# A change to a kernel

A Trainium2 kernel in Tile. Each change is traced through the code before it is run; then its result is given, and at the end why.

## The inputs

From the reference program:

~~~python
D_MODEL = 1024
BATCH = 1
SEQ = 1024
DEPTH = 1
DEC_BATCH = 8
DEC_SEQ = 16
PAST_LEN = 512
CHUNK = 64
N_META = 16
Q_BLOCK = 128
EPS = 1e-6
NEG = -1e30
FOX_HEADS = 8
FOX_HEAD_DIM = 64
FOX_W = FOX_HEADS * FOX_HEAD_DIM
FOX_SCALE = 1.0 / math.sqrt(FOX_HEAD_DIM)
MLA_HEADS = 8
MLA_NOPE = 64
MLA_ROPE = 32
MLA_V = 64
MLA_QK = MLA_NOPE + MLA_ROPE
MLA_Q_LORA = 384
MLA_KV_LORA = 256
MLA_SCALE = 1.0 / math.sqrt(MLA_QK)
ROPE_BASE = 10000.0
D_FF = 2816
CONV_W = 3
OFF_FK = FOX_W
OFF_FV = 2 * FOX_W
OFF_FF = 3 * FOX_W
OFF_CQ = OFF_FF + FOX_HEADS
OFF_CKV = OFF_CQ + MLA_Q_LORA
OFF_KR = OFF_CKV + MLA_KV_LORA
OFF_GATE = OFF_KR + MLA_ROPE
IN_WIDTH = OFF_GATE + 2 * D_MODEL
kernel_name = 'fox_mla_gated_hybrid_stream_step'
_drawn_inputs = setup_inputs
def setup_inputs(seed: int = 0) -> dict:
    key = jax.random.key(seed)
    ks = jax.random.split(key, 32)
    nrm = lambda k, shape, s=1.0: jax.random.normal(k, shape, jnp.float32) * s
    gain = lambda k, shape: 1.0 + 0.1 * jax.random.normal(k, shape, jnp.float32)
    return {
        'x_prompt': nrm(ks[0], (BATCH, SEQ, D_MODEL)),
        'x_sample': nrm(ks[1], (DEC_BATCH, DEC_SEQ, D_MODEL)),
        'cache_fox_k': nrm(ks[2], (DEPTH, DEC_BATCH, PAST_LEN, FOX_HEADS, FOX_HEAD_DIM)),
        'cache_fox_v': nrm(ks[3], (DEPTH, DEC_BATCH, PAST_LEN, FOX_HEADS, FOX_HEAD_DIM)),
        'cache_fox_logf': jax.nn.log_sigmoid(4.0 + nrm(ks[4], (DEPTH, DEC_BATCH, PAST_LEN, FOX_HEADS))),
        'cache_mla_ckv': nrm(ks[5], (DEPTH, DEC_BATCH, PAST_LEN, MLA_KV_LORA)),
        'cache_mla_krope': nrm(ks[6], (DEPTH, DEC_BATCH, PAST_LEN, MLA_ROPE)),
        'state_ffn_conv': nrm(ks[7], (DEPTH, DEC_BATCH, CONV_W - 1, 2 * D_FF)),
        'meta_tokens': nrm(ks[8], (N_META, D_MODEL)),
        'norm_mix_g': gain(ks[9], (DEPTH, D_MODEL)),
        'w_in': nrm(ks[10], (DEPTH, D_MODEL, IN_WIDTH), D_MODEL ** -0.5),
        'b_forget': 4.0 + nrm(ks[11], (DEPTH, FOX_HEADS)),
        'mla_q_norm_g': gain(ks[12], (DEPTH, MLA_Q_LORA)),
        'w_uq': nrm(ks[13], (DEPTH, MLA_Q_LORA, MLA_HEADS * MLA_QK), MLA_Q_LORA ** -0.5),
        'mla_kv_norm_g': gain(ks[14], (DEPTH, MLA_KV_LORA)),
        'w_ukv': nrm(ks[15], (DEPTH, MLA_KV_LORA, MLA_HEADS * (MLA_NOPE + MLA_V)), MLA_KV_LORA ** -0.5),
        'w_o_fox': nrm(ks[16], (DEPTH, FOX_W, D_MODEL), FOX_W ** -0.5),
        'w_o_mla': nrm(ks[17], (DEPTH, MLA_HEADS * MLA_V, D_MODEL), (MLA_HEADS * MLA_V) ** -0.5),
        'w_out': nrm(ks[18], (DEPTH, D_MODEL, D_MODEL), D_MODEL ** -0.5),
        'norm_ffn_g': gain(ks[19], (DEPTH, D_MODEL)),
        'w_up': nrm(ks[20], (DEPTH, D_MODEL, 2 * D_FF), D_MODEL ** -0.5),
        'conv_w': nrm(ks[21], (DEPTH, CONV_W, 2 * D_FF), CONV_W ** -0.5),
        'conv_b': nrm(ks[22], (DEPTH, 2 * D_FF), 0.02),
        'w_down': nrm(ks[23], (DEPTH, D_FF, D_MODEL), D_FF ** -0.5),
        'norm_final_g': gain(ks[24], (D_MODEL,)),
    }
def setup_inputs(seed=0):
    import zlib
    import numpy as np
    out = dict(_drawn_inputs(seed))
    spreads = {}
    factors = {'cache_fox_logf': 4.769, 'mla_q_norm_g': 8.0, 'conv_b': 3.939}
    for name, (base, spread) in spreads.items():
        noise = np.random.default_rng([zlib.crc32(name.encode()), seed]).standard_normal(out[name].shape)
        drawn = base * np.exp(spread * noise) if base else spread * noise
        out[name] = __import__('jax').numpy.asarray(drawn.astype(out[name].dtype))
    for name, factor in factors.items():
        out[name] = (out[name] * factor).astype(out[name].dtype)
    return out
~~~

## The kernel

This version passes the check below. Parts that the changes do not touch are left out, as marked.

~~~python
import math
from contextlib import ExitStack
import numpy as np
import concourse.bacc as bacc
import concourse.bass as bass
import concourse.tile as tile
from concourse import mybir
from concourse.bass_utils import run_bass_kernel_spmd
F32 = mybir.dt.float32
F32R = mybir.dt.float32r
BF16 = mybir.dt.bfloat16
AF = mybir.ActivationFunctionType
# ... lines 13 to 16 left out
P = 128
D = 1024
KT = 8
NSMP = 128
NMETA = 16
NS = NSMP + NMETA
NF_ = 1024
NT = NS + NF_
NP = NMETA + NF_
PAST = 512
NK = PAST + 16
H = 8
DFF = 2816
# ... lines 30 to 35 left out
SM = 1
FW, FL = 1.5, 1.6
SORD = (1, 3, 0, 2)
SPANS = [(0, 304), (304, 608), (608, 912), (912, 1168)]
# ... lines 40 to 49 left out
        self.last = ins.ins.name
        return ins
    def matmul(self, *args, **kw):
        return self._put(self.eng.matmul(*args, **kw))
    def transpose(self, *args, **kw):
        return self._put(self.eng.transpose(*args, **kw))
def build(ctx, nc, tc, a):
# ... lines 57 to 61 left out
    def dma(o, i):
        sync.dma_start(o, i)
    def store(o, i):
        STORE.dma_start(o, i)
    STORE = sync
    def f(x):
        return x.bitcast(F32)
    dr = ctx.enter_context(tc.tile_pool(name="dr", bufs=1, space=DRAM))
    def scratch(name, shape):
        return dr.tile(shape, F32, name=name)
# ... lines 72 to 79 stand in the diff
    MQS, MRS = scratch("MQS", [512, NS]), scratch("MRS", [2, P, NS])
    MKH, MKL = scratch("MKH", [512, NP]), scratch("MKL", [512, NP])
    KRH, KRL = scratch("KRH", [32, NP]), scratch("KRL", [32, NP])
    KRS = scratch("KRS", [96, NS])
    CS, CTS = scratch("CS", [256, NS]), scratch("CTS", [NS, 256])
    FPR = scratch("FPR", [H, NP])
    LF, ZS = scratch("LF", [H, NT]), scratch("ZS", [H, NT])
    FSM = scratch("FSM", [64, NK])
    GL = scratch("GL", [16, P, NT])
    OFX, OML = scratch("OFX", [512, NT]), scratch("OML", [512, NT])
    YA = scratch("YA", [KT, P, NT])
    HR = scratch("HR", [KT, P, NT])
    psp = ctx.enter_context(tc.tile_pool(name="psp", bufs=1, space=PSUM))
# ... lines 93 to 103 left out
    def sbank():
        return bank("S", NB["S"], "sb")
    def tbank():
        return bank("T", NB["T"], "tb")
    def obank():
        return bank("O", NB["O"], "ob")
    cp = ctx.enter_context(tc.tile_pool(name="cp", bufs=1, side="left"))
    wp = ctx.enter_context(tc.tile_pool(name="wp", bufs=2, side="left"))
    def const(name, shape):
        t = cp.tile(shape, F32, name="c_" + name)
        dma(t, a[name])
        return t
# ... lines 116 to 118 left out
    def load_w(src, n, pl=None, bufs=None, eng=None, parts=1, between=None):
        pl = pl or wp
# ... lines 121 to 123 left out
        for i in range(parts):
            sl = slice(i * n // parts, (i + 1) * n // parts)
# ... lines 126 to 132 left out
        pe.matmul(ps, wh, xh, start=first, stop=False)
        pe.matmul(ps, wh, xl, start=False, stop=False)
        pe.matmul(ps, wl, xh, start=False, stop=last)
    def at(x, k):
        return x[k] if isinstance(x, list) else x[:, k]
    def dense(ps, w, m, xh, xl, kts, c0, c1, off=0, mst=P):
        wh, wl = w
        for k in range(kts):
            sl = slice(off + k * mst, off + k * mst + m)
# ... lines 142 to 156 left out
    def rsqrt(out, ps, inv, v, y, t, scale=1.0, pin=lambda i: i, between=()):
        act.activation(y, ps, AF.Ln, bias=epst, scale=inv)
        pin(dve.tensor_scalar(v, ps, inv, EPS, ALU.mult, ALU.add))
        act.activation(y, y, AF.Exp, scale=-0.5)
        for go in between:
# ... lines 162 to 169 left out
    def rstd(out, ps, n, inv, tp, scale=1.0):
# ... lines 171 to 175 left out
    with tc.tile_pool(name="rn", bufs=1, side="right") as rn:
# ... lines 177 to 204 left out
        ones = const("ones", [P, P])
        w0.append(load_w(a["w_a"][15], 1024, rn, 1))
        ident = const("ident", [P, P])
        gl0 = [rn.tile([P, NT], F32, name=f"gl0_{m}") for m in range(NG0)]
        for ci, (c0, c1) in enumerate(CHUNKS):
            bks = []
            for m in range(NG0):
                ps = nbank()[:, :c1 - c0]
                dense(ps, w0[m], P, xh, xl, KT, c0, c1)
                bks.append(ps)
            stats(ci, xcs[ci])
            if ci < 2:
                xcs.append(xprep(ci + 1))
            for m in range(NG0):
                dve.tensor_tensor(gl0[m][:, c0:c1], bks[m], rb[:, c0:c1], ALU.mult)
        for m in range(NG0):
            store(GL[m], gl0[m])
    toks = [(0, P), (P, NMETA)] + [(NS + P * j, P) for j in range(8)]
# ... lines 223 to 236 stand in the diff
    def row(name):
        return r1.tile([P, NT], F32, tag="row", bufs=2, name=name)
    def rowr(name, tag):
        return r1.tile([P, NT], F32R, tag=tag, bufs=2, name=name)
    def split(src, hi, lo, eng=None):
        act.activation(hi, src, AF.Copy)
        (eng or dve).tensor_tensor(lo, src, f(hi), ALU.subtract)
    def proj(wsrc, out, scale=None):
        w = load_w(wsrc, 1024)
        for c0, c1 in CHUNKS:
            ps = nbank()[:, :c1 - c0]
            dense(ps, w, P, xh, xl, KT, c0, c1)
            if scale is None:
                dve.tensor_tensor(out[:, c0:c1], ps, rb[:, c0:c1], ALU.mult)
# ... lines 251 to 260 stand in the diff
        store(a["o_fk"][rows, :], kf)
        store(KS[rows, :], kf[:, :NS])
        hi, lo = rowr("khi", "hi"), rowr("klo", "lo")
        split(kf[:, NSMP:], hi[:, NSMP:], lo[:, NSMP:])
        store(KFH[rows, :], f(hi[:, NSMP:]))
        store(KFL[rows, :], f(lo[:, NSMP:]))
    def fq_tile(i):
        qf = proj(a["w_a"][9 + i], row("qf"), -0.125)
        rows = slice(i * P, (i + 1) * P)
        store(QS[rows, :], qf[:, :NS])
        hi, lo = rowr("qhi", "hi"), rowr("qlo", "lo")
        split(qf[:, NS:], hi[:, NS:], lo[:, NS:])
        store(QH[rows, :], f(hi[:, NS:]))
        store(QL[rows, :], f(lo[:, NS:]))
    def fv_tile(i):
        vf = proj(a["w_v"][i], row("vf"))
        rows = slice(i * P, (i + 1) * P)
        store(a["o_fv"][rows, :], vf)
        tb = tbank()
        pe.transpose(tb[:, 0:P], vf[:, 0:P], ident)
        pe.transpose(tb[0:16, P:2 * P], vf[:, P:NS], ident)
        vs = rv.tile([P, 2, P], F32, tag="vs", bufs=2, name="vs")
        vmt = rv.tile([16, 2, 2, 64], F32R, tag="vmt", bufs=2, name="vmt")
        act.activation(vs[:, 0], tb[:, 0:P], AF.Copy)
        act.activation(vs[0:16, 1], tb[0:16, P:2 * P], AF.Copy)
        split(vs[0:16, 1].rearrange("p (h d) -> p h d", h=2), vmt[:, :, 0, :], vmt[:, :, 1, :])
# ... lines 287 to 293 stand in the diff
                t0 = NS + P * (4 * jq + jj)
                pe.transpose(tb[:, jj * P:(jj + 1) * P], vf[:, t0:t0 + P], ident)
# ... lines 296 to 302 stand in the diff
            act.activation(ssq, src, AF.Square)
        else:
            sq = row("sqr")
            act.activation(sq, src, AF.Square)
            pool.tensor_tensor(ssq, ssq, sq, ALU.add)
    with tc.tile_pool(name="rq", bufs=1, side="right") as rq:
# ... lines 309 to 323 left out
        for c0, c1 in CHUNKS:
# ... lines 325 to 333 left out
        for i in range(4):
# ... lines 335 to 341 left out
            rows = slice(i * P, (i + 1) * P)
# ... lines 343 to 351 left out
        for c0, c1 in CHUNKS:
# ... lines 353 to 372 left out
    with tc.tile_pool(name="rk", bufs=1, side="right") as rk:
# ... lines 374 to 381 left out
        for c0, c1 in CHUNKS:
# ... lines 383 to 386 left out
        cl = rk.tile([P, 2, NT], F32R, name="cl")
# ... lines 388 to 393 left out
        for t0, tn in ((0, P), (P, NMETA)):
# ... lines 395 to 401 left out
        for i in range(4):
            hi, lo = rowr("mkh", "hi"), rowr("mkl", "lo")
            for c0, c1 in ((NSMP, 390), (390, 780), (780, 1168)):
                ps = nbank()[:, :c1 - c0]
                dense(ps, w, P, ch, cl, 2, c0, c1, off=256 * i)
                split(ps, hi[:, c0:c1], lo[:, c0:c1])
            store(MKH[i * P:(i + 1) * P, :], f(hi[:, NSMP:]))
            store(MKL[i * P:(i + 1) * P, :], f(lo[:, NSMP:]))
        wuh, wul = load_w(a["w_uv"], 1024)
        for j, (t0, tn) in enumerate(toks[1:]):
            ps = nbank()
            for k in range(2):
                ks = slice(k * 512, (k + 1) * 512)
                th, tl = ch[:, k, t0:t0 + tn], cl[:, k, t0:t0 + tn]
                pe.matmul(ps[:tn], th, wuh[:, ks], start=(k == 0), stop=False)
                pe.matmul(ps[:tn], tl, wuh[:, ks], start=False, stop=False)
                pe.matmul(ps[:tn], th, wul[:, ks], start=False, stop=(k == 1))
            vhl = rk.tile([P, H, 2, 64], F32R, tag="vhl", bufs=2, name="vhm")
# ... lines 420 to 429 stand in the diff
        dma(wr, a["w_misc"])
        split(wr, wc[:, :, 0:64], wc[:, :, 64:128])
        trk = rm.tile([64, NT], F32, name="trk")
        dma(trk, a["ropek"])
        dve.tensor_tensor(trk, trk, rb[0:64], ALU.mult)
        kr = rm.tile([40, NT], F32, name="kr")
        kt2 = rm.tile([64, NT], F32, name="kt2")
        for c0, c1 in CHUNKS:
# ... lines 438 to 470 left out
        act.activation(e, e, AF.Exp, scale=-1.0)
        dve.tensor_scalar(d_, e, 2.0, None, ALU.add)
        dve.reciprocal(d_, d_)
# ... lines 474 to 476 left out
        for q in (15, 13, 11, 9, 7, 5, 3):
            dve.scalar_tensor_tensor(d_, d_, 1.0 / q, s2, ALU.add, ALU.mult)
        dve.scalar_tensor_tensor(d_, d_, 1.0, e, ALU.add, ALU.mult)
        dve.tensor_scalar(zz, zz, 0.0, None, ALU.min)
        dve.scalar_tensor_tensor(zz, d_, -2.0, zz, ALU.mult, ALU.add)
        store(a["o_lf"], zz)
        store(LF.rearrange("h (r t) -> (h r) t", r=16), zz)
        nl = rm.tile([H, NP], F32, name="nl")
        no = rm.tile([H, NP], F32, name="no")
# ... lines 486 to 491 stand in the diff
        for b in range(8):
            dma(ls[8 * b:8 * b + 8, PAST:], LF[:, 16 * b:16 * b + 16])
        dve.tensor_tensor_scan(lso, ones[0:64, 0:1].to_broadcast([64, NK]), ls, 0.0, ALU.mult, ALU.add)
        store(FSM, lso)
        fv_tile(2)
        fv_tile(3)
    rs1.close()
    fill = []
    credit = [0.0]
    def slices(cost):
        credit[0] += cost
        out = []
        while fill and credit[0] >= fill[0][0]:
            c, fn = fill.pop(0)
            credit[0] -= c
            out.append(fn)
        return out
    def filler(cost, pin=False):
        for fn in slices(cost):
            if pin:
                pe.pin()
            fn()
            if pin:
                pe.pin()
# ... lines 516 to 526 left out
    def dense_part(ps, w, x_h, x_l, kts, c0, c1, ks):
        for k in ks:
            sl = slice(k * P, (k + 1) * P)
            mm3(ps, w[0][:, sl], w[1][:, sl], x_h[k][:, c0:c1], x_l[k][:, c0:c1], k == 0, k == kts - 1)
    def gate_slice(m, ci, st, ks):
        def go():
            c0, c1 = CHUNKS[ci]
            if ks[0] == 0:
                if ci == 0:
                    next_w(st)
                st["ps"] = mmbank()[:, :c1 - c0]
            dense_part(st["ps"], st["w"], xh, xl, KT, c0, c1, ks)
            if ks[-1] == KT - 1:
                flush_gates()
                g = gst.tile([P, 390], F32, tag="g", bufs=4, name="gl")
                dve.tensor_tensor(g[:, :c1 - c0], st["ps"], rb[:, c0:c1], ALU.mult)
                late.append((GL[m, :, c0:c1], g[:, :c1 - c0]))
        return go
    late = []
    def flush_gates():
        while late:
            ins = sync.dma_start(*late.pop(0))
            tc.add_manual_dep(ins.ins, pe.last, mybir.DependencyInfo(mybir.DependencyClass.NoSync,
                                                                    mybir.DependencyReason.DATA), reason="late store")
    ofh, ofl, ya = [], [], []
    def ya_prep(k, ci):
        def go():
            c0, c1 = CHUNKS[ci]
            if ci == 0:
                ofh.append(big(f"ofh{k}"))
                ofl.append(big(f"ofl{k}"))
            g = gst.tile([P, 390], F32, tag="g", bufs=4, name="oraw")
            dma(g[:, :c1 - c0], OFX[k * P:(k + 1) * P, c0:c1])
            split(g[:, :c1 - c0], ofh[k][:, c0:c1], ofl[k][:, c0:c1])
        return go
    def ya_slice(m, ci, st, ks):
        def go():
            c0, c1 = CHUNKS[ci]
            if ks[0] == 0:
                if ci == 0:
                    next_w(st)
                    ya.append(big(f"ya{m}", F32))
                st["ps"] = mmbank()[:, :c1 - c0]
            dense_part(st["ps"], st["w"], ofh, ofl, 4, c0, c1, ks)
            if ks[-1] == 3:
                act.activation(ya[m][:, c0:c1], st["ps"], AF.Copy)
        return go
    for m in range(NG0, 16):
        st = {}
# ... lines 576 to 578 left out
    def softmax_tail(S, n, m, tp):
        rs = tp.tile([P, 1], F32, tag="rs", bufs=4, name="rs")
        ri = tp.tile([P, 1], F32, tag="ri", bufs=4, name="ri")
# ... lines 582 to 584 left out
    def mintile(tp):
        return tp.tile([P, 1], F32, tag="mx", bufs=8, name="mx")
    def evac_min(S, ps, bias, c0, c1, prev, tp):
        m = mintile(tp)
        dve.tensor_tensor_reduce(out=S[:, c0:c1], in0=ps, in1=bias, scale=1.0,
                                 scalar=(3.0e38 if prev is None else prev),
                                 op0=ALU.add, op1=ALU.min, accum_out=m)
        return m
    def p_transposes(S, meta, tp):
        if not meta:
            tb = tbank()
            for j in range(4):
                pe.transpose(tb[:, j * P:(j + 1) * P], S[:, j * P:(j + 1) * P], ident)
            pt = tp.tile([P, 512], F32, tag="pt", bufs=2, name="pt")
            act.activation(pt, tb, AF.Copy)
        else:
            pt = None
        o = 0 if meta else PAST
        tb = tbank()
# ... lines 604 to 609 left out
    with tc.tile_pool(name="sf", bufs=2, side="right") as sf:
# ... lines 611 to 641 left out
            S = sf.tile([P, n], F32, tag="S", bufs=3, name="Ss", padded_shape=[P, NK])
# ... lines 643 to 707 left out
    with tc.tile_pool(name="sm", bufs=2, side="right") as sm:
# ... lines 709 to 735 left out
        def mla_front(s):
# ... lines 737 to 759 left out
            S = sm.tile([P, n], F32, tag="S", bufs=3, name="Sm", padded_shape=[P, NK])
# ... lines 761 to 769 left out
        def mla_tr(st):
            s, S, cn, cr = st
            return (s, cn, cr) + p_transposes(S, s == 8, sm)
        def mla_pv(st):
            s, cn, cr, pt, pn = st
            meta = s == 8
            ts_ = slice(16 * s, 16 * s + 16)
            ob = obank()
            for t in range(2):
                o = ob[:, t * P:(t + 1) * P]
                cs = slice(t * P, (t + 1) * P)
# ... lines 781 to 797 left out
        osm = sm.tile([P, 4, NS], F32, tag="qn", bufs=1, name="osm", padded_shape=[P, H, NS])
        filler(FW, True)
        for p in range(4):
            ps = sbank()[:, :NS]
            for t in range(2):
                for hh in range(2):
                    c0 = t * 512 + p * P + 64 * hh
                    pe.matmul(ps[64 * hh:64 * hh + 64], wuvr[:, c0:c0 + 64], oab[:, t, 2 * p + hh, :],
                              start=(t == 0), stop=(t == 1))
            act.activation(osm[:, p, :], ps, AF.Copy)
        dma(OML.rearrange("(p f) t -> f p t", f=P)[:, :, :NS], osm)
    l3 = ExitStack()
    lp3 = l3.enter_context(tc.tile_pool(name="lp3", bufs=1, side="left"))
# ... lines 811 to 1047 stand in the diff
    pa.close()
    zh, zl = [], []
    with tc.tile_pool(name="mg", bufs=3, side="right") as mg:
        oh = mg.tile([P, 4, NT], F32R, bufs=1, name="oh")
        ol = mg.tile([P, 4, NT], F32R, bufs=1, name="ol")
        for c0, c1 in CHUNKS:
            for k in range(4):
                if k < 3:
                    r_ = gst.tile([P, 390], F32, tag="g", bufs=4, name="oraw")[:, :c1 - c0]
                    dma(r_, OML[k * P:(k + 1) * P, c0:c1])
                else:
                    r_ = o3[:, c0:c1]
                split(r_, oh[:, k, c0:c1], ol[:, k, c0:c1])
# ... lines 1061 to 1084 left out
    with tc.tile_pool(name="mw", bufs=1, side="right") as mw:
# ... lines 1086 to 1104 left out
    ff = fr.enter_context(tc.tile_pool(name="ff", bufs=2, side="left"))
# ... lines 1106 to 1116 left out
        for c0, c1 in CHUNKS:
# ... lines 1118 to 1120 left out
            v, t = (ff.tile([P, NT], F32, tag="hh", bufs=4, name="st") for i in range(2))
# ... lines 1122 to 1130 left out
        for c0, c1 in CHUNKS:
# ... lines 1132 to 1136 left out
        for (c0, c1), ps in zip(CHUNKS, pss):
# ... lines 1138 to 1150 left out
    GK = 2
    def down(grp, m, d0, d1, pin):
        ps = nbank()[:, :d1 - d0]
        n = len(grp) * GK
        for i in range(n):
            (wh, wl), hid = grp[i // GK]
            hh, hl = hid[i % GK]
# ... lines 1158 to 1168 left out
    pend = None
    for j in range(NPAIR):
# ... lines 1171 to 1173 left out
        if pend is not None and not late and j < NPAIR - 1:
            down_half(*pend, 0)
            down_half(*pend, 1)
            pend = None
# ... lines 1178 to 1182 left out
        hh = ff.tile([P, NT], F32R, tag="hh", bufs=4, name="hh")
# ... lines 1184 to 1194 left out
        if len(hid) == GK:
            pend = (j // GK, hid)
# ... lines 1197 to 1199 left out
    spans = SPANS
    OY = a["o_y"].rearrange("(m p) c -> p m c", p=P)
    MO = (4, 0, 5, 1, 6, 2, 7, 3)
    def fin_down(ci, i0, i1, pin):
        (c0, c1), st = spans[ci], sts[ci]
        n = c1 - c0
        last = ci == len(spans) - 1
# ... lines 1207 to 1231 left out
        (c0, c1), st = spans[ci], sts[ci]
# ... lines 1233 to 1240 left out
    def fin_scale(ci, m0, m1, pin, q=None):
        (c0, c1), st = spans[ci], sts[ci]
# ... lines 1243 to 1269 left out
def layout(inp):
    f32 = np.float32
    C = np.ascontiguousarray
    g = {k: np.asarray(v) for k, v in inp.items()}
    x = np.concatenate([g["x_sample"].reshape(NSMP, D), g["meta_tokens"], g["x_prompt"][0]], 0)
    A = {}
    A["xT"] = C(x.T.reshape(KT, P, NT).transpose(1, 0, 2))
    def vec(v, n):
        return C(v.reshape(n, P).T)
# ... lines 1279 to 1281 left out
    A["gq"] = vec(g["mla_q_norm_g"][0], 3)
    A["gkv"] = vec(g["mla_kv_norm_g"][0], 2)
    bf = np.zeros((40, 1), f32)
    bf[32:, 0] = g["b_forget"][0]
    A["bfor"] = bf
# ... lines 1287 to 1298 stand in the diff
    w = g["w_in"][0]
    fq, fk, fv, ffw, cqw, ckvw, krw, gl = np.split(w, [512, 1024, 1536, 1544, 1928, 2184, 2216], axis=1)
    A["w_a"] = wt(np.concatenate([cqw, ckvw, fk, fq, gl], 1))
    misc = np.concatenate([krw, ffw], 1)
    A["w_misc"] = C(np.pad(misc, ((0, 0), (0, 24))).reshape(KT, P, 64).transpose(1, 0, 2))
    A["w_v"] = wt(fv)
    wq = g["w_uq"][0].reshape(384, H, 96)
    wq = [C(wq[:, :, b:e]).reshape(384, -1) for b, e in ((0, 64), (64, 80), (80, 96))]
    wq = wt(np.concatenate(wq, 1))
    A["w_uq"] = C(wq.reshape(3, 2, P, 384).transpose(0, 2, 1, 3).reshape(3, P, 768))
    wkv = g["w_ukv"][0].reshape(256, H, 128)
    A["w_uk"] = C(wt(C(wkv[:, :, :64]).reshape(256, 512)).transpose(1, 0, 2).reshape(P, 1024))
    A["w_uv"] = C(wkv[:, :, 64:].reshape(2, P, 512).transpose(1, 0, 2).reshape(P, -1))
    A["wukT"] = C(wkv[:, :, :64].transpose(2, 1, 0))
    A["w_o"] = C(np.concatenate([wt(g["w_o_fox"][0]), wt(g["w_o_mla"][0])], 2))
# ... lines 1314 to 1325 left out
    cc = g["cache_mla_ckv"][0]
# ... lines 1327 to 1340 left out
def kernel(**inputs):
# ... lines 1342 to 1351 left out
    C = np.ascontiguousarray
# ... lines 1353 to 1355 left out
    cs = r["o_cs"].transpose(2, 1, 0).reshape(18, 2 * DFF)
# ... lines 1357 to 1364 left out
~~~

## The check

Each version is built for the chip and then run in the instruction-level simulator with its race detector on. The run must end, and the outputs must be finite and agree with the reference within bounds. A version can fail by a data race, a semaphore race, a deadlock, NaN or inf, wrong values, a read of memory that it has not written, or a refusal by the build. The simulator fills memory that was never written with NaN and refuses most reads of bytes that still belong to an earlier tile. Tile gives a tile its slot at its first write; tiles of one tag take their slots in the order in which the code first writes them, while other ready work may be reordered; a deadlock over slots is found when the kernel is built.

## Change 1, to the kernel above

~~~diff
--- before.py
+++ after.py
@@ -72,8 +72,7 @@
     QH, QL = scratch("QH", [512, NF_]), scratch("QL", [512, NF_])
     KFH, KFL = scratch("KFH", [512, NP]), scratch("KFL", [512, NP])
     QS, KS = scratch("QS", [512, NS]), scratch("KS", [512, NS])
-    VF, VM = scratch("VF", [8, P, 1024]), scratch("VM", [8, P, 1024])
-    VZF, VZM = scratch("VZF", [64, 2, 1024]), scratch("VZM", [64, 2, 1024])
+    VF, VM = scratch("VF", [NP, 1024]), scratch("VM", [NP, 1024])
     VS = scratch("VS", [NS, 512])
     MQH, MQL = scratch("MQH", [512, NF_]), scratch("MQL", [512, NF_])
     MRH, MRL = scratch("MRH", [2, P, NF_]), scratch("MRL", [2, P, NF_])
@@ -223,14 +222,17 @@
     gq = const("gq", [P, 3])
     gkv = const("gkv", [P, 2])
     bfor = const("bfor", [40, 1])
-    tri32 = const("tri", [P, P])
     c16 = const("c16", [P, 16])
-    dma(VZF, a["zv"])
-    dma(VZM, a["zv"])
+    d16 = const("d16", [16, 8])
     idb = cp.tile([P, P], BF16, name="idb")
-    trib = cp.tile([P, P], BF16, name="trib")
+    trib = cp.tile([P, 3, P], BF16, name="trib")
     dve.tensor_copy(idb, ident)
-    dve.tensor_copy(trib, tri32)
+    with tc.tile_pool(name="tt", bufs=1, side="right") as tt:
+        tri32 = tt.tile([P, 3, P], F32, name="tri32")
+        dma(tri32, a["tri"])
+        dve.tensor_copy(trib, tri32)
+    nfk = cp.tile([P, 9, H], F32, name="nfk")
+    pool.memset(nfk, 0.0)
     rs1 = ExitStack()
     r1 = rs1.enter_context(tc.tile_pool(name="r1", bufs=2, side="right"))
     rv = rs1.enter_context(tc.tile_pool(name="rv", bufs=2, side="right"))
@@ -251,10 +253,6 @@
             else:
                 dve.scalar_tensor_tensor(out[:, c0:c1], ps, scale, rb[:, c0:c1], ALU.mult, ALU.mult)
         return out
-    def put_meta(Z, cs, src):
-        z4 = Z.rearrange("(g w r) x c -> w x r g c", g=2, w=2)
-        for w in range(2):
-            store(z4[w, w][:, :, cs], src.unsqueeze(1).to_broadcast([16, 2, src.shape[-1]]))
     def fk_tile(i):
         kf = proj(a["w_a"][5 + i], row("kf"))
         rows = slice(i * P, (i + 1) * P)
@@ -287,7 +285,7 @@
         store(VS[0:P, i * P:(i + 1) * P], vs[:, 0])
         store(VS[P:NS, i * P:(i + 1) * P], vs[0:16, 1])
         cs = slice(i * 256, (i + 1) * 256)
-        put_meta(VZF, cs, f(vmt).rearrange("p h t d -> p (h t d)"))
+        store(VF[0:NMETA, cs], f(vmt).rearrange("p h t d -> p (h t d)"))
         for jq in range(2):
             tb = tbank()
             for jj in range(4):
@@ -296,7 +294,8 @@
             vhl = rv.tile([P, 8, 2, 64], F32R, tag="vhl", bufs=2, name="vhl")
             t4 = tb.rearrange("p (j d) -> p j d", d=64)
             split(t4, vhl[:, :, 0, :], vhl[:, :, 1, :])
-            store(VF[4 * jq:4 + 4 * jq, :, cs].rearrange("j p c -> p j c"),
+            v0 = NMETA + 512 * jq
+            store(VF[v0:v0 + 512, cs].rearrange("(j p) c -> p j c", p=P),
                 f(vhl).rearrange("p (j h) t d -> p j (h t d)", h=2))
     def sq_acc(pl, src, ssq, first):
         if first:
@@ -420,10 +419,7 @@
             p3 = ps.rearrange("p (h d) -> p h d", h=H)
             split(p3[:tn], vhl[:tn, :, 0, :], vhl[:tn, :, 1, :])
             vhl = f(vhl[:tn]).rearrange("p h t d -> p (h t d)")
-            if j:
-                store(VM[j - 1], vhl)
-            else:
-                put_meta(VZM, slice(0, 1024), vhl)
+            store(VM[t0 - NSMP:t0 - NSMP + tn, :], vhl)
     with tc.tile_pool(name="rm", bufs=1, side="right") as rm:
         wr = wp.tile([P, KT, 64], F32, tag="wr", name="wmr", padded_shape=[P, 16, 64])
         wc = wp.tile([P, KT, P], F32R, tag="wh", name="wmc")
@@ -486,6 +482,12 @@
         dma(nl, LF[:, NSMP:])
         dve.tensor_tensor_scan(no, ones[0:8, 0:1].to_broadcast([8, NP]), nl, 0.0, ALU.mult, ALU.add)
         store(FPR, no)
+        tb = tbank()
+        for j in range(9):
+            w = min(P, NP - P * j)
+            pe.transpose(tb[0:w, 8 * j:8 * j + 8], no[:, P * j:P * j + w], ident[0:8, 0:8])
+        act.activation(nfk[:, 0:8, :], tb[:, 0:64].rearrange("p (j h) -> p j h", h=H), AF.Copy, scale=-1.0)
+        act.activation(nfk[0:16, 8, :], tb[0:16, 64:72], AF.Copy, scale=-1.0)
         ls = rm.tile([64, NK], F32, name="ls")
         lso = rm.tile([64, NK], F32, name="lso")
         dma(ls[:, :PAST], a["clf"])
@@ -811,237 +813,258 @@
     o3 = lp3.tile([P, NT], F32, name="o3")
     pa = ExitStack()
     pp = pa.enter_context(tc.tile_pool(name="pp", bufs=2, side="right"))
+    NKP = 9 * P
+    sets = []
+    for i in range(2):
+        t = {"k1": pp.tile([112, NKP], F32R, bufs=1, name=f"k1_{i}"),
+             "k2": pp.tile([P, NKP], F32R, bufs=1, name=f"k2_{i}"),
+             "q1": pp.tile([P, NF_], F32R, bufs=1, name=f"q1_{i}"),
+             "q2": pp.tile([112, NF_], F32R, bufs=1, name=f"q2_{i}"),
+             "v": pp.tile([P, 9, P], F32R, bufs=1, name=f"v_{i}")}
+        pool.memset(f(t["k1"][:, NP:]), 0.0)
+        pool.memset(f(t["k1"][64:96, :NP]), 0.0)
+        pool.memset(f(t["k1"][96:112, :]), 1.0)
+        pool.memset(f(t["k2"][:, NP:]), 0.0)
+        pool.memset(f(t["q2"][64:96, :]), 0.0)
+        pool.memset(f(t["v"][:, 8, :]), 0.0)
+        sets.append(t)
     mz = pp.tile([P, NP], F32, bufs=1, name="mz")
-    def head_tiles(kind, h):
-        t = {}
+    onesr = pp.tile([P, P], F32R, bufs=1, name="onesr")
+    act.activation(onesr, ones, AF.Copy)
+    def head_tiles(idx):
+        kind, h = idx // H, idx % H
+        t = sets[idx % 2]
+        k1, k2, q1, q2, v = (t[n] for n in ("k1", "k2", "q1", "q2", "v"))
         hs = slice(64 * h, 64 * h + 64)
-        fox = kind == 0
-        np_ = P if fox else 96
-        k1 = pp.tile([np_, NP], F32R, tag="k1", name="k1", padded_shape=[P, NP])
-        q1 = pp.tile([np_, NF_], F32R, tag="q1", name="q1", padded_shape=[P, NF_])
-        q2 = pp.tile([np_, NF_], F32R, tag="q2", name="q2", padded_shape=[P, NF_])
-        if fox:
-            dma(f(k1[0:64]), KFH[hs])
-            dma(f(k1[64:128]), KFL[hs])
+        if kind == 0:
+            dma(f(k2[0:64, :NP]), KFH[hs])
+            dma(f(k2[64:128, :NP]), KFL[hs])
             for e in range(2):
                 dma(f(q1[64 * e:64 * e + 64]), QH[hs])
-                dma(f(q2[64 * e:64 * e + 64]), QL[hs])
-            fb = pp.tile([P, NP], F32, tag="x", name="fb", padded_shape=[P, NP])
+            fb = pp.tile([P, NP], F32, tag="x", name="fb")
             dma(fb, FPR[h:h + 1, :].to_broadcast([P, NP]))
             t["fb"] = fb
+            dma(f(k1[0:64, :NP]), KFH[hs])
+            dma(f(q2[0:64]), QL[hs])
         else:
-            k2 = pp.tile([96, NP], F32R, tag="x", name="k2", padded_shape=[P, NP])
-            dma(f(k1[0:64]), MKH[hs])
-            dma(f(k1[64:96]), KRH)
-            dma(f(k2[0:64]), MKL[hs])
-            dma(f(k2[64:96]), KRL)
+            rs = [slice(64 + 16 * r, 80 + 16 * r) for r in range(2)]
+            dma(f(k1[0:64, :NP]), MKH[hs])
+            dma(f(k1[64:96, :NP]), KRH)
             dma(f(q1[0:64]), MQH[hs])
+            for r in range(2):
+                dma(f(q1[rs[r]]), MRH[r, 16 * h:16 * h + 16])
+            dma(f(k2[0:64, :NP]), MKL[hs])
+            dma(f(k2[64:96, :NP]), KRL)
             dma(f(q2[0:64]), MQL[hs])
             for r in range(2):
-                dma(f(q1[64 + 16 * r:80 + 16 * r]), MRH[r, 16 * h:16 * h + 16])
-                dma(f(q2[64 + 16 * r:80 + 16 * r]), MRL[r, 16 * h:16 * h + 16])
-            t["k2"] = k2
-        V, Z = (VF, VZF) if fox else (VM, VZM)
-        v = pp.tile([P, 8, P], F32R, tag="v", name="v")
-        vm = pp.tile([64, 2, P], F32R, tag="vm", name="vm")
-        dma(f(v), V[:, :, h * P:(h + 1) * P].rearrange("j p c -> p j c"))
-        dma(f(vm), Z[:, :, h * P:(h + 1) * P])
-        t.update(k1=k1, q1=q1, q2=q2, v=v, vm=vm)
-        return t
-    def chunks(kind, s):
+                dma(f(q2[rs[r]]), MRL[r, 16 * h:16 * h + 16])
+    def head_values(idx):
+        kind, h = idx // H, idx % H
+        v = sets[idx % 2]["v"]
+        V = VM if kind else VF
+        cs = slice(h * P, (h + 1) * P)
+        dma(f(v[:, 0:8, :]), V[0:1024, cs].rearrange("(j p) c -> p j c", p=P))
+        dma(f(v[0:16, 8, :]), V[1024:NP, cs])
+    def fronts(idx):
+        kind = idx // H
+        t = sets[idx % 2]
+        mins = pp.tile([P, 8], F32, tag="mins", name="mins")
         out = []
-        for i in (2 * s, 2 * s + 1):
+        for i in range(8):
             n = NMETA + P * (i + 1)
             nch = -(-n // 512)
             st = -(-n // (2 * nch)) * 2
+            mn = {"m": None}
             for c in range(nch):
                 c0, c1 = c * st, min(n, (c + 1) * st)
-                out.append((i, c0, c1, (c1 - c0) * (3 if kind else 2) / 2400 + 0.05))
-        return out
-    def fronts(kind, h, s, t):
-        fox = kind == 0
-        SS = pp.tile([P, 16 + 2 * NP], F32, tag="S", bufs=3, name="S")
-        rs = pp.tile([P, 2], F32, tag="rs", bufs=4, name="rs")
-        ri = pp.tile([P, 2], F32, tag="ri", bufs=4, name="ri")
-        parts = []
-        mns = {2 * s: {"m": None}, 2 * s + 1: {"m": None}}
-        for i, c0, c1, cost in chunks(kind, s):
-                n, mn = NMETA + P * (i + 1), mns[i]
-                def part(i=i, n=n, c0=c0, c1=c1, lastc=c1 == n, mn=mn):
+                def part(i=i, n=n, c0=c0, c1=c1, lastc=c == nch - 1, mn=mn):
                     L = c1 - c0
-                    b0 = 16 + NP * (i % 2)
-                    S = SS[:, b0:b0 + NP]
                     qs = slice(i * P, (i + 1) * P)
-                    ps = sbank()[:, :L]
-                    if fox:
-                        pe.matmul(ps, t["q1"][:, qs], t["k1"][:, c0:c1], start=True, stop=False)
-                        pe.matmul(ps, t["q2"][:, qs], t["k1"][:, c0:c1], start=False, stop=not lastc)
+                    ps = tbank()[:, :L]
+                    if kind == 0:
+                        pe.matmul(ps, t["q1"][:, qs], t["k2"][:, c0:c1], start=True, stop=not lastc)
                         if lastc:
-                            pe.matmul(ps[:, L - P:L], idb, trib, start=False, stop=True)
+                            pe.matmul(ps[:, L - P:L], idb, trib[:, 0, :], start=False, stop=True)
                         bias = t["fb"][:, c0:c1]
                     else:
-                        pe.matmul(ps, t["q1"][:, qs], t["k1"][:, c0:c1], start=True, stop=False)
-                        pe.matmul(ps, t["q1"][:, qs], t["k2"][:, c0:c1], start=False, stop=False)
-                        pe.matmul(ps, t["q2"][:, qs], t["k1"][:, c0:c1], start=False, stop=True)
+                        pe.matmul(ps, t["q1"][0:96, qs], t["k1"][0:96, c0:c1], start=True, stop=True)
                         bias = mz[:, NP - n + c0:NP - n + c1]
-                    mn["m"] = evac_min(S, ps, bias, c0, c1, mn["m"], pp)
-                    if lastc:
-                        act.activation(S[:, :n], S[:, :n], AF.Exp, bias=mn["m"], scale=-1.0,
-                                       accum_out=rs[:, i % 2:i % 2 + 1])
-                        one = s <= SM
-                        if i % 2 == 0 and not one:
-                            dve.reciprocal(ri[:, 0:1], rs[:, 0:1])
-                            pool.tensor_scalar(S[:, :n], S[:, :n], ri[:, 0:1], 1.0, ALU.mult, ALU.mult)
-                        if i % 2:
-                            if one:
-                                dve.reciprocal(ri, rs)
-                                A = SS[:, 16:16 + n - P]
-                                pool.tensor_scalar(A, A, ri[:, 0:1], 1.0, ALU.mult, ALU.mult)
-                            else:
-                                dve.reciprocal(ri[:, 1:2], rs[:, 1:2])
-                            B = S[:, 16:n]
-                            pool.tensor_scalar(SS[:, 0:16], S[:, 0:16], ri[:, 1:2], 1.0, ALU.mult, ALU.mult)
-                            pool.tensor_scalar(B, B, ri[:, 1:2], 1.0, ALU.mult, ALU.mult)
-                parts.append((cost, part))
-        return SS, parts
-    def backs(kind, h, s, t, SS):
-        A, B = SS[:, 16:16 + NP], SS[:, 16 + NP:]
+                    junk = pp.tile([P, 512], BF16, tag="junk", name="junk")
+                    m = mins[:, i:i + 1] if lastc else mintile(pp)
+                    dve.tensor_tensor_reduce(out=junk[:, :L], in0=ps, in1=bias, scale=1.0,
+                                             scalar=(3.0e38 if mn["m"] is None else mn["m"]),
+                                             op0=ALU.add, op1=ALU.min, accum_out=m)
+                    mn["m"] = m
+                out.append(part)
+        st = {}
+        def low():
+            m2 = pp.tile([P, 16], F32R, tag="m2", name="m2")
+            act.activation(m2[:, 0:8], mins, AF.Copy, scale=-1.0)
+            dve.scalar_tensor_tensor(m2[:, 8:16], mins, -1.0, f(m2[:, 0:8]), ALU.mult, ALU.subtract)
+            st["m2"] = m2
+        def rows():
+            tb = tbank()
+            pe.transpose(tb[0:16, 0:P], f(st["m2"]), ident)
+            dve.tensor_tensor(t["q2"][96:112, :].rearrange("r (b q) -> r b q", b=8),
+                              tb[0:16, 0:P].unsqueeze(1).to_broadcast([16, 8, P]),
+                              d16.unsqueeze(2).to_broadcast([16, 8, P]), ALU.mult)
+        return out, low, rows
+    def backs(idx):
+        kind, h = idx // H, idx % H
         fox = kind == 0
-        st = {}
+        t = sets[idx % 2]
+        k1, k2, q1, q2, v = (t[n] for n in ("k1", "k2", "q1", "q2", "v"))
+        back = 16 if fox else 64
         out = []
-        def lift(jp):
-            def go():
-                tb = tbank()
-                last = jp == s
-                col = 0
-                spans = []
-                for j in (2 * jp, 2 * jp + 1):
-                    ks = slice(NMETA + P * j, NMETA + P * (j + 1))
-                    srcs = (B,) if j == 2 * s + 1 else (A, B)
-                    spans.append((j, col, P * len(srcs)))
-                    for S in srcs:
-                        pe.transpose(tb[:, col:col + P], S[:, ks], ident)
-                        col += P
-                if last:
-                    pe.transpose(tb[0:32, col:col + P], SS[:, 0:32], ident)
-                ph = pp.tile([P, 512], F32R, tag="ph", bufs=3, name="ph")
-                pl = pp.tile([P, 512], F32R, tag="pl", bufs=3, name="pl")
-                split(tb[:, :col], ph[:, :col], pl[:, :col])
-                if last:
-                    pm = pp.tile([64, P], F32R, tag="pm", name="pm")
-                    tm = tb[0:32, col:col + P]
-                    act.activation(pm[0:32], tm, AF.Copy)
-                    dve.tensor_tensor(pm[32:64], tm, f(pm[0:32]), ALU.subtract)
-                    st["pm"] = pm
-                st[jp] = (ph, pl, spans)
-            return go
-        def pv(jp):
-            def go():
-                if jp == 0:
-                    st["ob"] = obank()
-                ob = st["ob"]
-                ph, pl, spans = st.pop(jp)
-                for n_, (j, cc, w) in enumerate(spans):
-                    o = ob[:, 256 - w:256]
-                    pe.matmul(o, t["v"][:, j, :], ph[:, cc:cc + w], start=(jp == 0 and n_ == 0), stop=False)
-                    pe.matmul(o, t["v"][:, j, :], pl[:, cc:cc + w], start=False, stop=False)
-            return go
-        def finish():
-            ob = st["ob"]
-            pe.matmul(ob[:, 0:P], t["vm"][:, 1], st["pm"], start=False, stop=False)
-            pe.matmul(ob[:, P:256], t["vm"][:, 0], st["pm"], start=False, stop=True)
-            ot = pp.tile([64, 256], F32, tag="ot", name="ot")
-            act.activation(ot, ob[64:128, 0:256], AF.Copy)
-            if not fox and h >= 6:
-                r0 = 64 * (h % 2)
-                dve.tensor_tensor(o3[r0:r0 + 64, NS + 256 * s:NS + 256 * s + 256], ob[0:64, 0:256], ot, ALU.add)
-                return
-            of = pp.tile([64, 256], F32, tag="of", name="of")
-            dve.tensor_tensor(of, ob[0:64, 0:256], ot, ALU.add)
-            O = OFX if fox else OML
-            dma(O[64 * h:64 * h + 64, NS + 256 * s:NS + 256 * s + 256], of)
-        return [(lift(jp), pv(jp), finish if jp == s else None) for jp in range(s + 1)]
+        for half in range(2):
+            q0 = 512 * half
+            st = {}
+            jl = 8 if half else 4
+            for j in range(jl + 1):
+                cl = max(q0, P * j - back)
+                n = q0 + 512 - cl
+                m0, m1 = max(q0, P * j - back), min(q0 + 512, P * j - back + P)
+                c = m0 - (P * j - back)
+                def scores(j=j, cl=cl, n=n, m0=m0, m1=m1, c=c, st=st):
+                    ks, qs = slice(P * j, P * j + P), slice(cl, cl + n)
+                    ps = sbank()[:, :n]
+                    if fox:
+                        pe.matmul(ps, k2[:, ks], q1[:, qs], start=True, stop=False)
+                    else:
+                        pe.matmul(ps, k1[0:96, ks], q1[0:96, qs], start=True, stop=False)
+                        pe.matmul(ps, k2[0:96, ks], q1[0:96, qs], start=False, stop=False)
+                    mask = m1 > m0
+                    pe.matmul(ps, k1[:, ks], q2[:, qs], start=False, stop=not mask)
+                    if mask:
+                        pe.matmul(ps[:, m0 - cl:m1 - cl], idb, trib[:, 1 + kind, c:c + m1 - m0], start=False, stop=True)
+                    if j == 0:
+                        st["acc"] = pp.tile([P, 512], F32, tag="acc", name="acc")
+                    pt = st["acc"] if j == 0 else pp.tile([P, 512], F32, tag="P", bufs=3, name="pt")
+                    pt = pt[:, :n]
+                    if fox:
+                        act.activation(pt, ps, AF.Exp, bias=nfk[:, j, h:h + 1], scale=-1.0)
+                    else:
+                        act.activation(pt, ps, AF.Exp, scale=-1.0)
+                    ph = pp.tile([P, 512], F32R, tag="ph", bufs=3, name="ph")
+                    pl = pp.tile([P, 512], F32R, tag="pl", bufs=3, name="pl")
+                    split(pt, ph[:, :n], pl[:, :n])
+                    if j:
+                        sm_ = st["acc"][:, cl - q0:]
+                        pool.tensor_tensor(sm_, sm_, pt, ALU.add)
+                    st[j] = (ph, pl)
+                def pv(j=j, cl=cl, n=n, st=st, q0=q0, jl=jl):
+                    if j == 0:
+                        st["ob"] = obank()
+                    ph, pl = st.pop(j)
+                    o = st["ob"][:, cl - q0:]
+                    pe.matmul(o, v[:, j, :], ph[:, :n], start=(j == 0), stop=False)
+                    pe.matmul(o, v[:, j, :], pl[:, :n], start=False, stop=(j == jl))
+                def sums(st=st):
+                    ah = pp.tile([P, 512], F32R, tag="ph", bufs=3, name="ah")
+                    al = pp.tile([P, 512], F32R, tag="pl", bufs=3, name="al")
+                    split(st["acc"], ah, al)
+                    st["a"] = (ah, al)
+                def finish(st=st, q0=q0):
+                    ah, al = st["a"]
+                    rs = tbank()
+                    pe.matmul(rs, onesr, ah, start=True, stop=False)
+                    pe.matmul(rs, onesr, al, start=False, stop=True)
+                    ob = st["ob"]
+                    ot = pp.tile([64, 512], F32, tag="ot", bufs=1, name="ot")
+                    act.activation(ot, ob[64:128], AF.Copy)
+                    of = pp.tile([64, 512], F32, tag="of", name="of")
+                    dve.tensor_tensor(of, ob[0:64], ot, ALU.add)
+                    rv_ = pp.tile([64, 512], F32, tag="rvs", bufs=1, name="rvs")
+                    dve.reciprocal(rv_, rs[0:64])
+                    if not fox and h >= 6:
+                        r0 = 64 * (h % 2)
+                        pool.tensor_tensor(o3[r0:r0 + 64, NS + q0:NS + q0 + 512], of, rv_, ALU.mult)
+                        return
+                    pool.tensor_tensor(of, of, rv_, ALU.mult)
+                    O = OFX if fox else OML
+                    dma(O[64 * h:64 * h + 64, NS + q0:NS + q0 + 512], of)
+                cost = n * (2 if fox else 3) / 2236 + n * 2 / 2236 + 0.06
+                out.append((cost, scores, pv, (sums, finish) if j == jl else None))
+        return out
     def sweep():
-        units = [(kind, h, s) for kind in range(2) for h in range(H) for s in SORD]
-        tiles = {}
-        fq_ = []
-        ready = []
-        nxt = 0
-        def open_unit():
-            nonlocal nxt
-            if nxt == len(units):
-                return
-            kind, h, s = units[nxt]
-            i0 = nxt // 4
-            for hh in (i0, i0 + 1):
-                if hh < 2 * H and hh not in tiles:
-                    tiles[hh] = head_tiles(hh // H, hh % H)
-            t = tiles[i0]
-            SS, parts = fronts(kind, h, s, t)
-            fq_.extend((c, g, nxt) for c, g in parts)
-            ready.append(backs(kind, h, s, t, SS))
-            nxt += 1
-        def take(upto=None, cost=None):
-            used, out = 0.0, []
-            while fq_ and ((upto is not None and fq_[0][2] <= upto) or (cost is not None and used < cost)):
-                c, g, _ = fq_.pop(0)
-                out.append(g)
-                used += c
-            return used, out
         def emit(*items):
             for fn in items:
                 pe.pin()
                 fn()
-        mean = [sum(cost for s_ in SORD for _, _, _, cost in chunks(k_, s_)) / 10 for k_ in range(2)]
-        open_unit()
-        open_unit()
-        open_unit()
+        for i in range(2):
+            head_tiles(i)
+            head_values(i)
         filler(F2, True)
-        emit(*take(upto=1)[1])
+        parts, low, rows = fronts(0)
+        for n_, p_ in enumerate(parts):
+            emit(p_)
+            if n_ % 2:
+                filler(0.8, True)
+        low()
+        filler(2.0, True)
+        emit(rows)
         pend = []
-        for u, (kind, h, s) in enumerate(units):
-            if u == 4 * H:
+        kept = []
+        NU = 14
+        for idx in range(2 * H):
+            if idx == H:
                 emit(*[fn for _, fn in fill])
                 del fill[:]
-                emit(*pend)
+                for _, fn in pend:
+                    emit(*fn)
                 pend = []
                 for k in range(4):
                     for ci in range(3):
                         ya_prep(k, ci)()
-            if u == 8:
+            if idx == 2:
                 dma(o3[:, :NS], OML[3 * P:4 * P, :NS])
                 dma(mz, a["mz"])
-            if u == 4 * H + 2:
+            if idx == H:
                 for m in range(KT):
                     st = {}
                     for ci in range(3):
                         for ks in ((0, 1), (2, 3)):
                             fill.append((0.49 * len(ks), ya_slice(m, ci, st, ks)))
                 kept, fill[-NKEEP:] = fill[-NKEEP:], []
-            grp = ready[u]
-            share = sum(c for c, _, n_ in fq_ if n_ <= u + 2) / len(grp)
-            for gi, (lift, pv, end) in enumerate(grp):
-                used, fr_ = take(cost=share)
-                if gi == len(grp) - 1:
-                    more, f2 = take(upto=u + 1)
-                    used += more
-                    fr_ += f2
-                left = len(grp) - gi + sum(s_ + 1 for k_, _, s_ in units[u + 1:] if k_ == kind)
-                sl = slices(sum(c for c, _ in fill) / left + mean[kind] - used)
-                new = [pv] + ([end] if end else [])
-                k = max(min(1, len(pend)), len(pend) + len(new) - 2)
-                old, pend = pend[:k], pend[k:] + new
-                oth = [lift]
-                while sl or old:
-                    oth += sl[:1] + old[:1]
-                    del sl[:1], old[:1]
-                cut = [i * len(oth) // len(fr_) + 1 for i in range(len(fr_))]
-                for i, fn in enumerate(oth):
-                    emit(fn)
-                    emit(*[g for g, c_ in zip(fr_, cut) if max(c_, 1) == i + 1])
-            ready[u] = None
-            open_unit()
-        emit(*pend)
+            nxt = fronts(idx + 1) if idx + 1 < 2 * H else ([], None, None)
+            todo = list(nxt[0])
+            for u, (cost, scores, pv, end) in enumerate(backs(idx)):
+                last_kind = H - 1 - idx % H
+                left = NU - u + NU * last_kind
+                hold = 6 if idx == H else 0
+                share = 0.0 if (idx == H and u < hold) else sum(c for c, _ in fill) / max(1, left - max(0, hold - u))
+                if u < 2:
+                    share *= 1.5
+                sl = slices(share)
+                want = 0 if u < 6 else min(len(todo), -(-len(todo) // max(1, 13 - u)) if u < 13 else len(todo))
+                fr_ = [todo.pop(0) for _ in range(want)]
+                old = []
+                while pend and pend[0][0] <= idx * NU + u:
+                    old += pend.pop(0)[1]
+                pend.append((idx * NU + u + 2, [pv]))
+                if end:
+                    pend.append((idx * NU + u + 3, [end[1]]))
+                a_ = sl + old
+                b_ = [scores] + fr_
+                cut = [i * len(a_) // len(b_) for i in range(len(b_))]
+                for i in range(max(1, len(a_))):
+                    for g, c_ in zip(b_, cut):
+                        if c_ == i:
+                            emit(g)
+                    if i < len(a_):
+                        emit(a_[i])
+                if end:
+                    end[0]()
+                if u == 1 and 0 < idx < 2 * H - 1:
+                    head_values(idx + 1)
+                if u == 12 and nxt[1]:
+                    nxt[1]()
+            if nxt[2]:
+                emit(nxt[2])
+            if idx + 2 < 2 * H:
+                head_tiles(idx + 2)
+        for _, fn in pend:
+            emit(*fn)
         emit(*[fn for _, fn in kept])
     sweep()
     drain_fill()
@@ -1287,12 +1310,14 @@
     A["ones"] = np.ones((P, P), f32)
     A["ident"] = np.eye(P, dtype=f32)
     i = np.arange(P)
-    A["tri"] = np.where(i[None, :] <= i[:, None], 0.0, 1e30).astype(f32)
+    latent = np.where(i[:, None] < np.where(i[None, :] < 64, 16, 80), 0.0, 1e30)
+    later = i[None, :] <= i[:, None]
+    A["tri"] = C(np.stack([np.where(later, 0.0, 1e30), np.where(later.T, 0.0, 1e30), latent], 1)).astype(f32)
+    A["d16"] = (np.arange(16)[:, None] % 8 == np.arange(8)[None, :]).astype(f32)
     A["c16"] = np.where(np.arange(16)[None, :] <= (i % 16)[:, None], 0.0, 1e30).astype(f32)
     mz = np.zeros((P, NP), f32)
     mz[:, NP - P:] = np.where((i[None, :] // 64) <= (i[:, None] // 64), 0.0, 1e30)
     A["mz"] = mz
-    A["zv"] = np.zeros((64, 2, 1024), f32)
     def wt(w):
         K, M = w.shape
         return C(w.reshape(K // P, P, M // P, P).transpose(2, 1, 0, 3).reshape(M // P, P, -1))
~~~

### Trace

1. Hunks in order.
 - Scratch: `VF`, `VM` become `[NP, 1024]`; `VZF`, `VZM` go.
 - Constants: `tri` becomes `[P, 3, P]`, staged in a short pool `tt`; `trib` takes 3 planes; `d16` and `nfk` are new; `zv` loads go.
 - `put_meta` goes; the meta, `vhl` and `VM` stores use rows 0..1039.
 - In `rm`: nine transposes into a T bank, two ACT copies into `nfk`.
 - `pp`: two persistent sets k1/k2/q1/q2/v; new tags `mins`, `junk`, `m2`, `acc`, `P`, `rvs`; a new `sweep`.
 - `layout`: three mask planes, `d16`; `zv` removed.

2. V rows. `store(VF[0:NMETA, cs], ...)` writes 16 x 256. `v0 = NMETA + 512 * jq` gives rows 16..527 and 528..1039. `VM[t0 - NSMP:...]` gives 0..15 for t0=128, 16..143 for t0=144, and 912..1039 for t0=1040. `head_values` reads 0..1023 as eight blocks plus 1024..1039. All bytes have a writer, and key 128j+p matches column order in `KFH`. Nothing printed still reads `VZF`, `VZM` or `zv`.

3. `nfk`. `no` is `[8, 1040]`; w is 128 for j=0..7 and 16 for j=8. The first copy reads `tb[:, 0:64]`, fully written; the second reads `tb[0:16, 64:72]`, written by j=8. The memset supplies rows 16..127 of block 8. The tile holds -F, the negative of the row stored in `FPR`.

4. Are the set tiles fully defined? Columns 1040..1151 of `k1` and `k2` are zeroed, then rows 96..111 of `k1` become 1.0 across 1152 columns. For kind 0, `k1` rows 64..95 are zero up to NP, `q2` rows 64..95 are zero, `q1` gets QH twice and `k2` gets KFH over KFL. Rows 96..111 of `q2` come from `rows()`. `v[:, 8, :]` is zeroed before its 16 rows arrive. For kind 1, rows 64..95 of all four receive rope data, and the stale rows 96..127 of `k2`, `q1` stay outside `[0:96]`. No unwritten byte is read.

5. Does the shift have the right sign? Queries carry -0.125, so the front takes m = min(-qk + F). `m2` holds -m as high and low parts. `d16` selects r%8==b, so row r of `q2` is nonzero only in block b, and the ones rows sum to -m. The back computes exp(-(-qk - m) - F) = exp(qk - F + m), at most about 1. MLA takes m from the high product alone; the normalizer is summed from the same shifted values, so the approximation cancels.

6. Masks, Fox: `back=16`; block j starts at query 128j-16, and plane 1 is zero where p <= c. Half 0, j=0: cl=0, c=16, 112 columns, slice 16:128. Half 0, j=4: cl=496, n=16, c=0. Half 1, j=4: cl=512, c=16, m1=624. Half 1, j=8: cl=1008, n=16; padded keys p>=16 see c<=15 and are masked. MLA: `back=64`, plane 2 admits p<16 for c<64, else p<80. Query 128j-64+c sees keys below 16+64(q//64+1), giving exactly these two bounds. j=8 has cl=960, n=64 and c=0..63, so only the 16 real keys remain. Masked terms are exp(-1e30)=0.

7. Front chunks: n=1040 gives nch=3, st=348, last length 344 >= 128; n=528 gives two of 264. The count is 1+1+1+2+2+2+2+3 = 14 parts. At u=6..12 `want` is 2 each trip (14/7, 12/6, ..., 2/1), so all eight `mins` columns exist before `low` at u=12. The `cut` indices stay below len(a_), so no part is dropped.

8. Could `v` be overwritten under a late pv? There are 5+9=14 units, matching NU. pv of u=13 is due at (idx+1)*14+1, thus emitted by u=1 of the next head, and `head_values(idx+2)` follows in that trip. `head_tiles(idx+2)` touches k1..q2 after the last scores; pending pv and finish read none of those. Tile's dependency tracking orders the DMA after the matmuls.

9. Could slots close a cycle? In tag `ph` the order is s3, s4, ah, s5, s6, s7. s5 takes s3's slot, freed by pv3, emitted after scores5's matmuls on PE. The wait sits on the ACT split, so PE reaches pv3. s7 takes `ah`'s slot, freed by finish at u=7. PE emits scores7 first, then finish; finish's T bank needs an earlier front reduction on DVE, independent of s7. If a front part stands between them, its reduction is ready work on DVE and depends on its own matmul, its bias tile and earlier reductions, not on s7. `old` at u=7 is [finish, pv5], so the O bank is released before pv5 opens the next. `acc` has two slots and is read by `sums` before the second reuse. No cycle appears; the NB counts are left out.

10. PSUM groups: pv j=0 starts over all 512 columns, later j add to suffixes, and j==jl stops. The mask matmul falls inside its score group's columns. Finish at +3 follows the last pv at +2. Semaphores stay with Tile.

11. Operand legality. Only ACT, DVE and PE touch PSUM; Pool reads `of`, `rv_`, `acc` and `pt`, all SBUF. The `rows` multiply has one PSUM input, one SBUF input and output at partition 96. Pool writes `o3[64:128]` from inputs at partition 0 for h=7, a start shift that was DVE's before; the Trainium skill does not say Pool forbids differing quadrant starts. `junk` is bf16, but `accum_out` is F32 and the reduction is a min; the builder's test of it is not printed.

12. Space in `pp`. Each set is 4608+4608+4096+4096+4608=22016, two are 44032. Then mz 4160, onesr 512, fb 8320, junk 2048, small tags about 450, acc 4096, P/ph/pl 18432, ot/of/rvs 8192: about 90240. Before: about 90500, with S at 25152. `cp` grows by nfk 288 and d16 32, while trib's growth equals the removed tri32. Net growth is tens of bytes; the full total cannot be formed.

13. Ends. At idx=8 fill and pend are flushed before `ya_prep` reads `OFX`, so all Fox finishes precede. `mz` is loaded at idx=2, first needed for fronts(8) at idx=7. `o3` sample columns load at idx=2, the rest at heads 6 and 7.

14. Forecast: no fault was followed to a failure. The riskiest new access is the persistent set reuse, closed by `if u == 1 and 0 < idx < 2 * H - 1` standing after the last late pv. Left over are the `o3` start shift on Pool, the bf16 `junk` and tight space. A pass is likely.

Verdict before the run: it passes the check (chance of passing: 75 in 100).

### Result

The version passed the check. It also gave the right result on a Trainium2 chip.

## Why change 1 passed

A near version was refused by the build:

~~~text
AssertionError: memset: ap has dtype dt.float32r, which MEMSET cannot write (the compiler back end fails NEFF generation with NCC_IXCG864, an ISA check); memset a float32 bitcast of the access pattern instead, ap.bitcast(dt.float32), which fills it with the constant's float32 bits (a float32r matmul truncates the low 12 mantissa bits of whatever the tile holds)
  line 1367, in kernel: build(ctx, nc, tc, args)
  line 824, in build: pool.memset(t["k1"][:, NP:], 0.0)
~~~

From that version to this one (the hunks that bear on the fault; 3 others are left out):

~~~diff
--- before.py
+++ after.py
@@ -822,12 +822,14 @@
              "q2": pp.tile([112, NF_], F32R, bufs=1, name=f"q2_{i}"),
              "v": pp.tile([P, 9, P], F32R, bufs=1, name=f"v_{i}")}
-        pool.memset(t["k1"][:, NP:], 0.0)
-        pool.memset(t["k1"][64:96, :NP], 0.0)
-        pool.memset(t["k1"][96:112, :], 1.0)
-        pool.memset(t["k2"][:, NP:], 0.0)
-        pool.memset(t["q2"][64:96, :], 0.0)
-        pool.memset(t["v"][:, 8, :], 0.0)
+        pool.memset(f(t["k1"][:, NP:]), 0.0)
+        pool.memset(f(t["k1"][64:96, :NP]), 0.0)
+        pool.memset(f(t["k1"][96:112, :]), 1.0)
+        pool.memset(f(t["k2"][:, NP:]), 0.0)
+        pool.memset(f(t["q2"][64:96, :]), 0.0)
+        pool.memset(f(t["v"][:, 8, :]), 0.0)
         sets.append(t)
     mz = pp.tile([P, NP], F32, bufs=1, name="mz")
+    onesr = pp.tile([P, P], F32R, bufs=1, name="onesr")
+    act.activation(onesr, ones, AF.Copy)
     def head_tiles(idx):
         kind, h = idx // H, idx % H
@@ -857,4 +859,7 @@
             for r in range(2):
                 dma(f(q2[rs[r]]), MRL[r, 16 * h:16 * h + 16])
+    def head_values(idx):
+        kind, h = idx // H, idx % H
+        v = sets[idx % 2]["v"]
         V = VM if kind else VF
         cs = slice(h * P, (h + 1) * P)
@@ -1050,4 +1056,6 @@
                 if end:
                     end[0]()
+                if u == 1 and 0 < idx < 2 * H - 1:
+                    head_values(idx + 1)
                 if u == 12 and nxt[1]:
                     nxt[1]()
~~~

The easiest place to break is the one-time fill of the persistent float32r sets. The near version wrote `pool.memset(t["k1"][:, NP:], 0.0)` on an F32R tile. Its message names that line and states the deciding rule: MEMSET cannot write dtype float32r, so a float32 bitcast must be filled instead. This rule comes from the message, not from a skill page.

This version wraps all six fills, as in `pool.memset(f(t["k1"][:, NP:]), 0.0)`, and `f` is `x.bitcast(F32)`. The message adds that a float32r matmul truncates the low 12 mantissa bits. The only constants are 0.0 and 1.0, whose mantissa bits are all zero, so the ones rows of `k1`, which multiply the -m rows of `q2`, and the zero padding stay exact.

Two other places hold by printed lines. `if u == 1 and 0 < idx < 2 * H - 1` stands after the last late `pv` of the previous head. The near version called the value loads inside `head_tiles`; that order was not run, since the build stopped at the first of the six fills. Planes 1 and 2 of `trib` mask the padded keys of block 8.

The trace in hindsight. The forecast of a pass was right, but no step decided the fault that the near version shows. Step 4 says "rows 96..111 of `k1` become 1.0" without testing the dtype MEMSET is given, and step 11's legality check omits the six fills.

Step 7 has one false phrase: "The `cut` indices stay below len(a_)". With `a_` empty every `cut` is 0, which equals len(a_); `range(max(1, len(a_)))` is what still emits those parts. The other counts recheck: 14 parts, 14 units, 22016 bytes per set, about 90240 in `pp`.

Step 9 left the bank counts in `NB` open, step 11 the bf16 `junk` and Pool's shifted `o3` write, and step 12 the full space total. The build, simulator and chip accepted all of them.

To carry over. When a change pre-fills float32r tiles with `memset`, check that every fill goes through a float32 bitcast and that the constant's low 12 mantissa bits are zero if a float32r matmul reads it.
